# A change to a kernel

A Trainium2 kernel in Tile for eight cores. Each change is traced through the code before it is run; then its result is given, and at the end why.

## The inputs

From the reference program:

~~~python
D_MODEL = 1024
BATCH = 1
SEQ = 256
DEPTH = 4
N_MIXERS = 4
D_FF = 2816
EPS = 1e-6
MASK_VALUE = -1e30
DIL_PATTERNS = ((128, 1), (512, 4), (2048, 16))
N_GROUPS_A = len(DIL_PATTERNS)
HEADS_PER_GROUP = 8
HEAD_DIM_A = 64
ATTN_WIDTH = HEADS_PER_GROUP * HEAD_DIM_A
BAND_BLOCK = 64
CONV_WIDTH = 31
FOURIER_GROUPS = 4
FOURIER_GROUP_DIM = D_MODEL // FOURIER_GROUPS
GLA_HEADS = 4
GLA_DK = D_MODEL // 2
GLA_DV = D_MODEL
GLA_HEAD_K = GLA_DK // GLA_HEADS
GLA_HEAD_V = GLA_DV // GLA_HEADS
GLA_GATE_RANK = 16
GLA_TAU = 16.0
GLA_CHUNK = 64
N_ATTN_LAYERS = (DEPTH + 3) // 4
N_CONV_LAYERS = (DEPTH + 2) // 4
N_FOURIER_LAYERS = (DEPTH + 1) // 4
N_GLA_LAYERS = DEPTH // 4
kernel_name = "hybrid_interleaved_bidir_encoder"
F32 = jnp.float32
_drawn_inputs = setup_float32
def setup_float32(seed: int = 0) -> dict:
    key = jax.random.key(0)
    ks = iter(jax.random.split(key, 32))
    def nrm(shape, fan_in):
        return jax.random.normal(next(ks), shape, F32) * (fan_in ** -0.5)
    def gain(shape):
        return 1.0 + 0.02 * jax.random.normal(next(ks), shape, F32)
    def bias(shape, scale=0.02):
        return scale * jax.random.normal(next(ks), shape, F32)
    D = D_MODEL
    return {
        "x": jax.random.normal(next(ks), (BATCH, SEQ, D), F32),
        "norm_g": gain((DEPTH, 3, D)),
        "final_norm_g": gain((D,)),
        "ffn_w1": nrm((DEPTH, 2, D, D_FF), D),
        "ffn_w3": nrm((DEPTH, 2, D, D_FF), D),
        "ffn_w2": nrm((DEPTH, 2, D_FF, D), D_FF),
        "attn_w_qkv": nrm((N_ATTN_LAYERS, D, N_GROUPS_A * 3 * ATTN_WIDTH), D),
        "attn_w_o": nrm((N_ATTN_LAYERS, ATTN_WIDTH, D), ATTN_WIDTH),
        "conv_w_pw1": nrm((N_CONV_LAYERS, D, 2 * D), D),
        "conv_b_pw1": bias((N_CONV_LAYERS, 2 * D)),
        "conv_w_dw": nrm((N_CONV_LAYERS, CONV_WIDTH, D), CONV_WIDTH),
        "conv_b_dw": bias((N_CONV_LAYERS, D)),
        "conv_ln_g": gain((N_CONV_LAYERS, D)),
        "conv_ln_b": bias((N_CONV_LAYERS, D)),
        "conv_w_pw2": nrm((N_CONV_LAYERS, D, D), D),
        "conv_b_pw2": bias((N_CONV_LAYERS, D)),
        "fnet_w": nrm((N_FOURIER_LAYERS, D, D), D),
        "fnet_b": bias((N_FOURIER_LAYERS, D)),
        "gla_w_in": nrm((N_GLA_LAYERS, D, 2 * GLA_DK + 2 * GLA_DV), D),
        "gla_w_a1": nrm((N_GLA_LAYERS, 2, D, GLA_GATE_RANK), D),
        "gla_w_a2": nrm((N_GLA_LAYERS, 2, GLA_GATE_RANK, GLA_DK), GLA_GATE_RANK),
        "gla_b_a": bias((N_GLA_LAYERS, 2, GLA_DK), 0.1),
        "gla_norm_g": gain((N_GLA_LAYERS, GLA_DV)),
        "gla_w_o": nrm((N_GLA_LAYERS, GLA_DV, D), GLA_DV),
    }
def setup_float32(seed=0):
    import zlib
    import numpy as np
    out = dict(_drawn_inputs(seed))
    spreads = {}
    factors = {'final_norm_g': 2.773,
     'conv_b_pw1': 4.027,
     'conv_ln_g': 4.01,
     'conv_ln_b': 4.43,
     'conv_b_pw2': 2.822,
     'fnet_b': 3.279,
     'gla_b_a': 3.538,
     'gla_norm_g': 8.0}
    for name, (base, spread) in spreads.items():
        noise = np.random.default_rng([zlib.crc32(name.encode()), seed]).standard_normal(out[name].shape)
        drawn = base * np.exp(spread * noise) if base else spread * noise
        out[name] = __import__('jax').numpy.asarray(drawn.astype(out[name].dtype))
    for name, factor in factors.items():
        out[name] = (out[name] * factor).astype(out[name].dtype)
    return out
def setup_inputs():
    return {k: jnp.asarray(v).astype(jnp.bfloat16) for k, v in setup_float32(0).items()}
~~~

## The kernel

This version passes the check below. Parts that the changes do not touch are left out, as marked.

~~~python
import numpy as np
import ml_dtypes
from concourse import mybir
import concourse.bass as bass
BF = mybir.dt.bfloat16
F32 = mybir.dt.float32
U8 = mybir.dt.uint8
ACT = mybir.ActivationFunctionType
ALU = mybir.AluOpType
AX = mybir.AxisListType
GROUPS = [list(range(8))]
EPS = 1e-6
GO = [0, 2, 1]
FT = [(0, 128), (128, 128), (256, 96)]
def input_shard_spec():
    A = ("core_a", "core_b", "hbm")
    H = ("core_a", "core_b")
    return {
        "ffn_w1": (None, None, None, A),
        "ffn_w3": (None, None, None, A),
        "ffn_w2": (None, None, A, None),
        "attn_w_o": (None, A, None),
# ... lines 23 to 35 left out
def _slopes():
    s = np.exp2(-8.0 * np.arange(1, 25, dtype=np.float64) / 24).astype(np.float32)
    hi = s.astype(ml_dtypes.bfloat16).astype(np.float32)
    both = np.stack([hi, s - hi], axis=-1).reshape(3, 8, 2).transpose(1, 0, 2).reshape(8, 1, 6)
    return np.ascontiguousarray(np.broadcast_to(both, (8, 128, 6))).astype(np.float32)
def _dist():
    i = np.arange(256)[:, None]
    j = np.arange(256)[None, :]
    dist = np.abs(i - j)
    out = np.zeros((128, 2, 3, 256), dtype=np.float32)
    valid = [dist <= 64, (dist % 4) == 0, (dist % 16) == 0]
    for g in range(3):
        b = np.where(valid[g], -dist, -1e33)
        for t in range(2):
            out[:, t, g] = b[t * 128 : t * 128 + 128]
    return out.astype(ml_dtypes.bfloat16).reshape(128, 6 * 256)
def _dft():
    k = np.arange(256)
    ang = 2 * np.pi * ((k[:, None] * k[None, :]) % 256) / 256
    c = np.cos(ang) / 16
    s = np.sin(ang) / 16
    out = np.stack([c, s, -s])
    out = out.reshape(3, 2, 128, 256).transpose(2, 0, 1, 3)
    return np.ascontiguousarray(out).astype(ml_dtypes.bfloat16)
def _gla_masks():
    j = np.arange(128)[:, None]
    i = np.arange(128)[None, :]
    same = (j // 64) == (i // 64)
    return np.stack([same & (j <= i), same & (j > i)], axis=1).astype(np.uint8)
def kernel(tc, ins, outs):
    nc = tc.nc
    V, S, T, P, SP = nc.vector, nc.scalar, nc.tensor, nc.gpsimd, nc.sync
# ... lines 68 to 79 left out
    ):
        PB = {"up": 3, "y": 2, "m": 3}
        def bk(tag, name=None, dt=F32, n=512):
            return ps.tile([128, n], dt, tag=tag, bufs=PB[tag], name=name or tag)
# ... lines 84 to 86 left out
        def gate(inst, after):
            if after is not None:
                tc.add_manual_dep(
                    inst.ins, after.ins.name,
                    mybir.DependencyInfo(mybir.DependencyClass.Sync, mybir.DependencyReason.DATA),
                    reason="paced load")
        def load(dst, src, after=None):
            i = SP.dma_start(out=dst, in_=src)
            gate(i, after)
            return i
        mms, clock = [], [0.0]
        def MM(o, w, x, start, stop):
            m = T.matmul(o, w, x, start=start, stop=stop, skip_group_check=True)
            clock[0] += x.shape[-1] / 2000.0
            mms.append((clock[0], m))
            return m
        def anchor(inst, us):
            clock[0] += us
            mms.append((clock[0], inst))
        def idle(us):
            clock[0] += us
        def cost(ap):
            n = 1
            for d in ap.shape:
                n *= d
            run = ap.shape[-1] * 2
            return n * 2 / 330e3 * (2 if run < 512 else 1) + 0.1
        def halves(p, least):
            n = p[0].shape[1]
            if cost(p[1]) < least or n % 2:
                return [p]
            return [(p[0][:, a : a + n // 2], p[1][:, a : a + n // 2]) for a in (0, n // 2)]
        def paced(pieces, lo=0.0, hi=0.95, fine=True):
            pieces = [q for p in pieces for q in halves(p, 0.5 if fine else 1.0)]
            cs = [cost(p[1]) for p in pieces]
            done, k = 0.0, 0
            for p, c in zip(pieces, cs):
                f = lo + (hi - lo) * done / sum(cs)
                done += c
                while mms[k][0] < f * clock[0] and k < len(mms) - 1:
                    k += 1
                load(p[0], p[1], mms[k][1])
            mms.clear()
            clock[0] = 0.0
        def warm(n):
            w = bk("m", "warm")
            for _ in range(n):
                T.matmul(w[:, 0:128], ones[:], ones[:], start=True, stop=True, skip_group_check=True)
        feed = []
        def drip(n, inst):
            for _ in range(min(n, len(feed))):
                p = feed.pop(0)
                load(p[0], p[1], inst)
        def follow(inst, first):
            tc.add_manual_dep(
                inst.ins, first.ins.name,
                mybir.DependencyInfo(mybir.DependencyClass.NoSync, mybir.DependencyReason.DATA),
                reason="send order")
        def now(pieces):
            for p in pieces:
                load(p[0], p[1])
        ident = wp.tile([128, 128], BF, name="ident")
        ones = wp.tile([128, 128], BF, name="ones")
        V.memset(ones[:], 1.0 / 1024)
        mones = wp.tile([128, 1], BF, name="mones")
        V.memset(mones[:], -1.0 / 1024)
        xs = wp.tile([128, 2, 1024], BF, name="xs", tag="sh1")
        vec0 = wp.tile([8, 128], BF, name="vec0")
        vec1 = wp.tile([16, 128], BF, name="vec1")
        xo = wp.tile([128, 2, 128], BF, name="xo")
# ... lines 157 to 161 left out
        def load_ffn(n):
            l, k = n // 2, n % 2
            w1 = fw.tile([128, 8, 352], BF, name="w1")
            w3 = fw.tile([128, 8, 352], BF, name="w3")
            w2 = fw.tile([128, 3, 1024], BF, name="w2")
            s1 = ins["ffn_w1"][l, k].rearrange("(c p) f -> p c f", p=128)
            s3 = ins["ffn_w3"][l, k].rearrange("(c p) f -> p c f", p=128)
            ffw[n] = (w1, w3, w2)
            out = []
            for c in range(0, 8, 2):
                out.append((w1[:, c : c + 2], s1[:, c : c + 2]))
                out.append((w3[:, c : c + 2], s3[:, c : c + 2]))
            for c in range(3):
                r = min(128, 352 - c * 128)
                out.append((w2[:r, c, :], ins["ffn_w2"][l, k, c * 128 : c * 128 + r]))
            ld[n] = out
            return out
        now(load_ffn(0)[:8])
        load(xs[:, 1, :], ins["x"][0, 128:256, :])
        now(ld[0][8:])
        load(xo[:], ins["x"][0].rearrange("(t p) (r d) -> r p t d", p=128, d=128)[bass.ds(pid, 1)][0])
        slope = wp.tile([128, 6], F32, name="slope")
# ... lines 184 to 186 left out
        vec2 = wp.tile([64, 128], BF, name="vec2")
        VO = {}
        def load_vecs():
            out = []
            r = 0
            def put(nm, n, src):
                nonlocal r
                VO[nm] = r
                out.append((vec2[r : r + n, :], src))
                r += n
            put("wdw", 31, ins["conv_w_dw"][0])
            bp = ins["conv_b_pw1"].rearrange("o (t r p) -> r (o t) p", t=2, p=128)
            put("bpw1", 2, bp[bass.ds(pid, 1)].rearrange("r t p -> (r t) p"))
            put("bdw", 1, ins["conv_b_dw"][:, :])
            put("lng", 1, ins["conv_ln_g"][:, :])
            put("lnb", 1, ins["conv_ln_b"][:, :])
            put("bpw2", 1, ins["conv_b_pw2"][:, :])
            put("fb", 1, ins["fnet_b"][:, :])
            put("ba", 2, ins["gla_b_a"][0])
            put("gn", 1, ins["gla_norm_g"][:, :])
            return out
        dist = wp.tile([128, 6, 256], BF, name="dist", tag="sh2")
        sdiag = wp.tile([128, 6, 128], BF, name="sdiag")
        wqkv = wp.tile([128, 8, 576], BF, name="wqkv", tag="sh3")
        wo = wp.tile([64, 1024], BF, name="wo", tag="sh4")
        def load_attn():
            out = []
            src = ins["attn_w_qkv"][0].rearrange("(c p) (t r d) -> r t p c d", p=128, r=8, d=64)
            order = [0, 3, 1, 4, 6, 7, 2, 5, 8]
            for n, t in enumerate(order):
                out.append((wqkv[:, :, n * 64 : n * 64 + 64], src[bass.ds(pid, 1), t][0]))
            for t in range(2):
                out.append((dist[:, t * 3 : t * 3 + 3, :], c_dist[:, t * 768 : t * 768 + 768].rearrange("p (a b) -> p a b", b=256)))
            out.append((wo[:], ins["attn_w_o"][0]))
            return out
        wpw1 = wp.tile([128, 8, 256], BF, name="wpw1", tag="sh1")
        wpw2 = wp.tile([128, 8, 128], BF, name="wpw2")
        def load_conv():
            out = []
            src = ins["conv_w_pw1"][0].rearrange("(c p) (t r d) -> r t p c d", p=128, r=8, d=128)
            for t in range(2):
                out.append((wpw1[:, :, t * 128 : t * 128 + 128], src[bass.ds(pid, 1), t][0]))
            src = ins["conv_w_pw2"][0].rearrange("(c p) d -> p c d", p=128)
            for c in range(0, 8, 4):
                out.append((wpw2[:, c : c + 4], src[:, c : c + 4]))
            return out
        wf = wp.tile([128, 8, 128], BF, name="wf")
        dft = wp.tile([128, 3, 2, 256], BF, name="dft")
        def load_four():
            out = []
            src = ins["fnet_w"][0].rearrange("(c p) d -> p c d", p=128)
            for c in range(0, 8, 4):
                out.append((wf[:, c : c + 4], src[:, c : c + 4]))
            for i in range(3):
                out.append((dft[:, i], c_dft[:, i]))
            four.extend(out)
            return out
        gw = wp.tile([128, 8, 640], BF, name="gw", tag="sh3")
        ga1 = wp.tile([128, 8, 32], BF, name="ga1")
        ga2 = wp.tile([32, 256], BF, name="ga2")
        gwo = wp.tile([128, 1024], BF, name="gwo", tag="sh4")
        gmask = wp.tile([128, 2, 128], U8, name="gmask")
        def load_gla():
# ... lines 250 to 252 left out
            for n, t in enumerate(idx):
                for c in range(0, 8, 4):
                    out.append((gw[:, c : c + 4, n * 128 : n * 128 + 128], src[bass.ds(t, 1), :, c : c + 4][0]))
            for d in range(2):
                out.append((ga1[:, :, d * 16 : d * 16 + 16], ins["gla_w_a1"][0, d].rearrange("(c p) r -> p c r", p=128)))
                out.append((ga2[d * 16 : d * 16 + 16, d * 128 : d * 128 + 128], ins["gla_w_a2"][0, d]))
            out.append((gwo[:], ins["gla_w_o"][0]))
            out.append((gmask[:], c_mask[:, :, :]))
            lg_.extend(out)
            return out
        V.memset(ga2[:], 0.0)
        ones256 = wp.tile([128, 1], BF, name="ones256")
        V.memset(ones256[:], 1.0 / 256)
        mhalf = wp.tile([128, 2], F32, name="mhalf")
        V.memset(mhalf[:], -0.5)
        identf = wp.tile([128, 128], F32, name="identf")
        HALF = range(2)
        gcol = wp.tile([128, 8], F32, name="gcol")
        gown = wp.tile([128, 2, 13], F32, name="gown")
        hT, ssq, h = [None, None], [None, None], [None, None]
        for t in HALF:
            ssq[t] = ac.tile([128, 8], F32, tag=f"ssq{t}", name=f"ssq{t}")
            V.memset(ssq[t][:], EPS / 7.0)
        def initial(t):
            hT[t] = ac.tile([128, 8, 128], BF, tag=f"hT{t}", name=f"hT{t}")
            xq = ac.tile([128, 1024], BF, name="xq", bufs=1)
            def square():
                S.activation(xq[:], xs[:, t, :], ACT.Square, scale=1.0 / 32.0, accum_out=ssq[t][:, 0:1])
            if t == 0:
                square()
            pts = [bk(("y", "m")[t], "xps", BF, 1024) for _ in range(2)]
            for c in range(8):
                T.transpose(pts[c // 4][:, (c % 4) * 128 : (c % 4) * 128 + 128], xs[:, t, c * 128 : c * 128 + 128], ident[:])
            yield
            if t == 0:
                pt = bk("m", "gps", BF, 1024)
                T.transpose(pt[:, 0:8], vec0[:], ident[0:8, 0:8])
                V.tensor_copy(gcol[:], pt[:, 0:8])
                warm(5)
            for cc in range(4):
                V.tensor_scalar(hT[t][:, cc, :], pts[0][:, cc * 128 : cc * 128 + 128], gcol[:, cc : cc + 1], None, op0=ALU.mult)
                c = cc + 4
                S.activation(hT[t][:, c, :], pts[1][:, cc * 128 : cc * 128 + 128], ACT.Copy, scale=gcol[:, c : c + 1])
            if t == 0:
                V.tensor_copy(identf[:], ident[:])
            yield
            if t == 1:
                square()
            yield
        def own_state():
            pt = bk("m", "ops", BF, 1024)
            T.transpose(pt[:, 0:13], vec1[0:13, :], ident[0:13, 0:13])
            V.tensor_copy(gown[:, 0, :], pt[:, 0:13])
            V.tensor_scalar(gown[:, 1, :], pt[:, 0:13], 0.5, None, op0=ALU.mult)
            pt = bk("m", "xops", BF, 1024)
            for t in HALF:
                T.transpose(pt[:, t * 128 : t * 128 + 128], xo[:, t, :], ident[:])
            for t in HALF:
                h[t] = ac.tile([128, 128], F32, name=f"h{t}")
                V.tensor_copy(h[t][:], pt[:, t * 128 : t * 128 + 128])
        def own_g(n, half=0):
            return gown[:, half, n : n + 1]
        def rcol(parts):
            rc = ac.tile([128, 1], F32, name="rc", bufs=4)
            V.reduce_sum(rc[:], parts, AX.X)
            powed[0] = P.tensor_tensor(rc[:], rc[:], mhalf[:, 0:1], ALU.pow)
            return rc
        def brow(cols, name="rs", dt=F32):
            n = cols.shape[1]
            bp = bk("m", "bp")
            for i in range(n):
                MM(bp[:, i * 128 : i * 128 + 128], cols[:, i : i + 1].to_broadcast([128, 128]), identf[:], True, True)
            rs = ac.tile([128, n, 128], dt, name=name)
            S.copy(rs[:], bp[:, 0 : n * 128].rearrange("p (n s) -> p n s", n=n))
            return rs
        pending, early, fillers, sent, powed = [], [], [], [None], [None]
        def fill(n):
            for _ in range(min(n, len(fillers))):
                fillers.pop(0)()
        def slot(part=2):
            if pending:
                for _ in range(part):
                    if next(pending[0], None) is None:
                        pending.clear()
                        break
        def scaled(base, gi):
            hp = ac.tile([128, 128], F32, name="hp", bufs=4)
            V.tensor_scalar(hp[:], base, own_g(gi), None, op0=ALU.mult)
            return hp
        def send_state(cc, t, src, scale, base, hp, gi, sems, dst, sqd):
            hg = ac.tile([128, 128], BF, name="hg", bufs=4)
            V.scalar_tensor_tensor(hg[:], src, own_g(gi, int(scale == 0.5)), hp[:], op0=ALU.mult, op1=ALU.add)
            hn = ac.tile([128, 128], F32, tag=f"h{t}", name=f"h{t}")
            V.scalar_tensor_tensor(hn[:], src, scale, base, op0=ALU.mult, op1=ALU.add)
            sq = ac.tile([128, 128], BF, name="sq", bufs=4)
            S.activation(sq[:], hn[:], ACT.Square)
            i1 = cc.remote_dma_broadcast_einops(dst[:], hg[:], remote_sem=sems[0], repeat="R p f -> S p R f")
            sent[0] = cc.last_trigger
            yield 2
            sp = bk("m", "ss")
            MM(sp[:, 0:1], sq[:], ones[:, 0:1], True, True)
            so = ac.tile([128, 1], F32, name="so", bufs=4)
# ... lines 355 to 359 left out
        def out_tiles(t):
            dst = ac.tile([128, 8, 128], BF, tag=f"hT{t}", name=f"hT{t}")
            sqd = ac.tile([128, 8], F32, tag=f"ssq{t}", name=f"ssq{t}")
            return dst, sqd
        def evac(t, ys, rc=None):
            y = ac.tile([128, 8, 128], BF, tag=f"ys{t}", name=f"ys{t}")
            if rc is None:
                V.tensor_copy(y[:, 0:4, :], ys[0][:].rearrange("p (c s) -> p c s", c=4))
                S.copy(y[:, 4:8, :], ys[1][:].rearrange("p (c s) -> p c s", c=4))
                return y
            V.tensor_scalar(y[:, 0:4, :], ys[0][:].rearrange("p (c s) -> p c s", c=4), rc, None, op0=ALU.mult)
            S.activation(y[:, 4:8, :], ys[1][:].rearrange("p (c s) -> p c s", c=4), ACT.Copy, scale=rc)
            return y
        def reduce_send(t, y, scale, gi):
            z = ac.tile([128, 8, 128], BF, tag=f"z{t}", name=f"z{t}")
# ... lines 375 to 387 left out
        def last_send(cc, t, z, dst, sqd):
            pt = bk("m", "hps")
            MM(pt[:, 0:128], h[t][:], identf[:], True, True)
            hr = ac.tile([128, 128], F32, name="hr")
# ... lines 392 to 396 left out
            hn = ac.tile([128, 128], F32, name="hnr")
            V.scalar_tensor_tensor(hn[:], sm[:, 0:128], 0.5, hr[:], op0=ALU.mult, op1=ALU.add)
            hg = ac.tile([128, 128], BF, name="hgr")
            V.tensor_tensor(hg[:], hn[:], grow[:], ALU.mult)
            sq = ac.tile([128, 128], BF, name="sq", bufs=4)
            so = ac.tile([128, 1], F32, name="so", bufs=4)
# ... lines 403 to 410 left out
        grow = wp.tile([128, 128], F32, name="grow")
        def final_row():
            pt = bk("m", "gps2")
            MM(pt[:, 0:128], gown[:, 0, 12:13].to_broadcast([128, 128]), identf[:], True, True)
            S.copy(grow[:], pt[:, 0:128])
        def start(gen):
            next(gen)
            pending.append(gen)
        def direct_send(t, src, base, hp, gi):
            dst, sqd = out_tiles(t)
            with tc.collective(replica_groups=GROUPS, shared_outs=[dst[:], sqd[:]], sems=2, stream=f"s{t}") as cc:
                yield from send_state(cc, t, src, 1.0, base, hp, gi, cc.sems, dst, sqd)
        def out_mm(w, x, tag="y"):
            ys = [bk(tag, "y"), bk(tag, "y")]
            for d in range(2):
                MM(ys[d][:], x, w[:, d * 512 : d * 512 + 512], True, True)
            return ys
        def out_proj(t, ys, rc, scale, gi, w0=14, w1=16):
            y = evac(t, ys, rc)
            if t == 1:
                warm(w0)
                slot(1)
                warm(w1)
                slot()
            start(reduce_send(t, y, scale, gi))
        def ffn(gi, nl):
            w1, w3, w2 = ffw.pop(nl)
            def up_half(t, fi, cs):
                f0, fn = FT[fi]
                for c in cs:
                    MM(ups[fi][:fn, 0:128], w1[:, c, f0 : f0 + fn], hT[t][:, c, :], c == 0, c == 7)
                    MM(ups[fi][:fn, 128:256], w3[:, c, f0 : f0 + fn], hT[t][:, c, :], False, c == 7)
            def scale_up(fi):
                f0, fn = FT[fi]
                tt = ac.tile([128, 2, 128], BF, name="tt", bufs=4)
                if fi == 2:
                    for i in range(2):
                        V.tensor_tensor(tt[:fn, i, :], ups[fi][:fn, i * 128 : i * 128 + 128], rs[:fn, 0, :], ALU.mult)
                else:
                    V.tensor_tensor(tt[:fn], ups[fi][:fn, 0:256].rearrange("p (a s) -> p a s", a=2),
                                    rs[:fn].to_broadcast([fn, 2, 128]), ALU.mult)
                sg = ac.tile([128, 128], BF, name="sg", bufs=4)
                S.activation(sg[:fn], tt[:fn, 0, :], ACT.Silu)
                return tt, sg
            def gate_up(fi, tt, sg):
                fn = FT[fi][1]
                V.tensor_tensor(act[:fn, fi, :], sg[:fn], tt[:fn, 1, :], ALU.mult)
            def down(fi):
                f0, fn = FT[fi]
                for d in range(2):
                    MM(ys[d][:], act[:fn, fi, :], w2[:fn, fi, d * 512 : d * 512 + 512], fi == 0, fi == 2)
            for t in HALF:
                act = ac.tile([128, 3, 128], BF, name="act")
# ... lines 464 to 470 left out
                else:
                    up_half(t, 0, range(8))
                    cut = 6 if t else 3 if early else 1 if nl == 5 else 6
                    while early:
                        early.pop(0)()
                    up_half(t, 1, range(cut))
                    rs = brow(rc[:])
# ... lines 478 to 488 left out
                ys = [bk("y"), bk("y")]
                down(0)
                slot()
                gate_up(2, *s2)
                if nl == 0 and t == 0:
                    next(x1)
                fill(8)
                down(1)
                down(2)
                y = evac(t, ys)
                if nl == 0 and t == 0:
                    next(x1)
                    own_state()
                start(reduce_send(t, y, 0.5, gi))
                if nl == 0 and t == 0:
                    for q in range(6):
                        V.tensor_scalar(sdiag[:, q, :], ident[:], slope[:, q : q + 1], None, op0=ALU.mult)
        def attention(gi):
            with tc.sbuf_pool(name="mp_attn", bufs=2, reuse_waits="tile") as mp:
                sps = [[bk("up", "s00"), bk("up", "s01")], [bk("y", "s10"), bk("y", "s11")]]
                def sreg(t, o):
                    return sps[t][o // 2][:, (o % 2) * 256 : (o % 2) * 256 + 256]
                def put_bias(t):
                    for o, g in enumerate(GO):
                        for q in range(2):
                            MM(sreg(t, o), sdiag[:, g * 2 + q, :], dist[:, t * 3 + g, :], q == 0 and o != 1, False)
                qk = mp.tile([128, 4, 256], BF, name="qk", bufs=1)
                vs = mp.tile([128, 2, 192], BF, name="vs", bufs=1)
                def project(t):
                    put_bias(t)
                    s = slice(t * 128, t * 128 + 128)
                    rc = rcol(ssq[t][:])
                    ab = bk("m", "ab")
                    for c in range(8):
                        for i in range(2):
                            MM(ab[:, i * 128 : i * 128 + 128], wqkv[:, c, i * 128 : i * 128 + 128], hT[t][:, c, :], c == 0 and i == 0, c == 7)
                    rs = brow(rc[:])
                    r = rs[:, 0, :]
                    V.scalar_tensor_tensor(qk[:, 0, s], ab[:, 0:128], 0.125, r, op0=ALU.mult, op1=ALU.mult)
                    V.tensor_tensor(qk[:, 1, s], ab[:, 128:256], r, ALU.mult)
                    if t == 0:
                        slot(1)
                    cd = bk("m", "cd")
                    for c in range(8):
                        for i in range(2):
                            MM(cd[:64, i * 128 : i * 128 + 128], wqkv[:, c, 256 + i * 64 : 320 + i * 64], hT[t][:, c, :], c == 0 and i == 0, c == 7)
                    if t == 1:
                        vals(t, rc)
                    V.scalar_tensor_tensor(qk[:64, 2, s], cd[:64, 0:128], 0.125, r[:64], op0=ALU.mult, op1=ALU.mult)
                    V.tensor_tensor(qk[:64, 3, s], cd[:64, 128:256], r[:64], ALU.mult)
                    if t == 0:
                        slot()
                        vals(t, rc)
                def vals(t, rc):
                    vp = bk("m", "vp")
                    for c in range(8):
                        MM(vp[:, 0:192], hT[t][:, c, :], wqkv[:, c, 384:576], c == 0, c == 7)
                    S.activation(vs[:, t, :], vp[:, 0:192], ACT.Copy, scale=rc[:])
                project(0)
                S.preload_act_table_set("exp_and_others")
                project(1)
                for t in HALF:
                    for o, g in enumerate(GO):
                        lo, hi, a = ((0, 64, 0), (64, 128, 0), (0, 64, 2))[g]
                        MM(sreg(t, o), qk[lo:hi, a, t * 128 : t * 128 + 128], qk[lo:hi, a + 1, :], False, True)
                warm(27)
                mx, pr, sm, rls, pT, tp, op, oT = ([None, None] for _ in range(8))
                for t in HALF:
                    mx2 = mp.tile([128, 2], F32, name="mx2")
                    anchor(V.reduce_max(mx2[:, 0:1], sps[t][0][:], AX.X, negate=True), 1.0)
                    anchor(V.reduce_max(mx2[:, 1:2], sps[t][1][:, 0:256], AX.X, negate=True), 0.4)
                    mx[t] = mp.tile([128, 1], F32, name="mx")
                    V.tensor_tensor(mx[t][:], mx2[:, 0:1], mx2[:, 1:2], ALU.min)
                def exps(t):
                    pr[t] = mp.tile([128, 768], BF, name="pr")
                    sm[t] = mp.tile([128, 2], F32, name="smx")
                    anchor(S.activation(pr[t][:, 0:512], sps[t][0][:], ACT.Exp, bias=mx[t][:], accum_out=sm[t][:, 0:1]), 0.6)
                    S.activation(pr[t][:, 512:768], sps[t][1][:, 0:256], ACT.Exp, bias=mx[t][:], accum_out=sm[t][:, 1:2])
                def inverse(t):
                    rl = mp.tile([128, 1], F32, name="rl")
                    V.tensor_tensor(rl[:], sm[t][:, 0:1], sm[t][:, 1:2], ALU.add)
                    V.reciprocal(rl[:], rl[:])
                    rls[t] = rl
                def flip(t):
                    tp[t] = [bk("m", "tp0"), bk("m", "tp1")]
                    for k in range(6):
                        MM(tp[t][k // 3][:, (k % 3) * 128 : (k % 3) * 128 + 128], pr[t][:, k * 128 : k * 128 + 128], ident[:], True, True)
                def flip_out(t):
                    pT[t] = mp.tile([128, 768], BF, name="pT")
                    V.tensor_copy(pT[t][:, 0:384], tp[t][0][:, 0:384])
                    if t == 0:
                        V.tensor_copy(pT[t][:, 384:768], tp[t][1][:, 0:384])
                    else:
                        S.copy(pT[t][:, 384:768], tp[t][1][:, 0:384])
                def values(t):
                    op[t] = bk("up", "op")
                    for k in range(6):
                        g, jt = GO[k // 2], k % 2
                        MM(op[t][:64, 0:128], vs[:, jt, g * 64 : g * 64 + 64], pT[t][:, k * 128 : k * 128 + 128], k == 0, k == 5)
                    oT[t] = mp.tile([64, 128], BF, name="oT")
                    V.tensor_copy(oT[t][:], op[t][:64, 0:128])
                exps(0)
                exps(1)
                flip(0)
                warm(5)
                flip_out(0)
                inverse(0)
                inverse(1)
                values(0)
                flip(1)
                flip_out(1)
                out_proj(0, out_mm(wo, oT[0][:]), rls[0][:], 1.0, gi)
                values(1)
                warm(6)
                out_proj(1, out_mm(wo, oT[1][:], "up"), rls[1][:], 1.0, gi, 14, 14)
                warm(12)
                S.preload_act_table_set("silu_and_others")
                early.append(lambda: slot(1))
        vcol = wp.tile([128, 64], F32, name="vcol")
        diag = wp.tile([128, 31, 128], BF, name="diag", tag="sh2")
        hbg = wp.tile([128, 1], F32, name="hbg")
        def prep_vecs():
            pt = bk("m", "vps", BF, 1024)
            T.transpose(pt[:, 0:41], vec2[0:41, :], ident[0:41, 0:41])
            V.tensor_copy(vcol[:, 0:41], pt[:, 0:41])
            def one(k):
                if k % 2:
                    S.activation(diag[:, k, :], ident[:], ACT.Copy, scale=vcol[:, k : k + 1])
                else:
                    V.tensor_scalar(diag[:, k, :], ident[:], vcol[:, k : k + 1], None, op0=ALU.mult)
            for k in range(31):
                fillers.append(lambda k=k: one(k))
            o = VO["bpw1"] + 1
            V.tensor_scalar(hbg[:], vcol[:, o : o + 1], 0.5, None, op0=ALU.mult)
        def vc(nm, i=0):
            return vcol[:, VO[nm] + i : VO[nm] + i + 1]
        wab = wp.tile([128, 8, 256], BF, name="wab")
        def prep_four(units):
            for u in units:
                pt = bk("m", "abp")
                for cs in range(2):
                    for kc in range(2):
                        MM(pt[:, cs * 128 : cs * 128 + 128], dft[:, cs, kc, (u % 2) * 128 : (u % 2) * 128 + 128],
                           wf[:, u // 2 * 2 + kc, :], kc == 0, kc == 1)
                S.copy(wab[:, u, :], pt[:, 0:256])
        zpad = wp.tile([128, 286], BF, name="zpad")
        V.memset(zpad[:], 0.0)
        def conv(gi):
            with tc.sbuf_pool(name="mp_conv", bufs=2, reuse_waits="tile") as mp:
                cv, zc, zq, zb, hb, zst, zT, var, ms = ([None, None] for _ in range(9))
                def glu(t):
# ... lines 640 to 645 left out
                    ct = mp.tile([128, 2, 128], F32, name="ct")
                    V.tensor_tensor(ct[:, 1, :], up[:, 128:256], rs[:, 0, :], ALU.mult)
                    th = mp.tile([128, 128], F32, name="th")
# ... lines 649 to 652 left out
                def taps(t, a, b, ks, first):
                    for k in ks:
                        MM(cv[t][:, a:b], diag[:, k, :], zpad[:, k + t * 128 + a : k + t * 128 + b], first and k == 0, k == 30)
                def biased(t):
                    zb[t] = mp.tile([128, 128], BF, name="zb")
                    S.activation(zb[t][:], cv[t][:, 0:128], ACT.Identity, bias=vc("bdw"))
                    zq[t] = mp.tile([128, 128], BF, name="zq")
                    S.activation(zq[t][:], cv[t][:, 0:128], ACT.Square, bias=vc("bdw"))
                def stats(t):
                    zst[t] = mp.tile([128, 8, 3], F32, name="zst")
                    with tc.collective(replica_groups=GROUPS, shared_outs=[zst[t][:]], sems=1, stream=f"s{t}") as cc:
# ... lines 664 to 667 left out
                        so = mp.tile([128, 3], F32, name="zso")
# ... lines 669 to 671 left out
                    zc[t] = mp.tile([128, 128], F32, name="zc")
                    V.tensor_scalar(zc[t][:], cv[t][:, 0:128], vc("bdw"), None, op0=ALU.add)
                    return cc.last_trigger
                def moments(t):
                    ms[t] = mp.tile([128, 3], F32, name="ms")
                    V.reduce_sum(ms[t][:], zst[t][:].rearrange("p r k -> p k r"), AX.X)
                    var[t] = mp.tile([128, 1], F32, name="var")
                    V.scalar_tensor_tensor(var[t][:], ms[t][:, 0:1], ms[t][:, 2:3], ms[t][:, 1:2], op0=ALU.mult, op1=ALU.add)
                    V.tensor_scalar(var[t][:], var[t][:], 0.0, EPS, op0=ALU.max, op1=ALU.add)
                    P.tensor_tensor(var[t][:], var[t][:], mhalf[:, 0:1], ALU.pow)
                zn = [None, None]
                def center(t):
                    rows = bk("m", "lnr")
                    MM(rows[:, 0:128], ms[t][:, 0:1].to_broadcast([128, 128]), identf[:], True, True)
                    zn[t] = mp.tile([128, 128], F32, name="zn")
                    V.tensor_tensor(zn[t][:], zc[t][:], rows[:, 0:128], ALU.subtract)
                def norm(t):
                    rows = bk("m", "lnr")
                    MM(rows[:, 0:128], var[t][:].to_broadcast([128, 128]), identf[:], True, True)
                    V.tensor_tensor(zn[t][:], zn[t][:], rows[:, 0:128], ALU.mult)
                    za = mp.tile([128, 128], BF, name="za")
                    S.activation(za[:], zn[t][:], ACT.Silu, bias=vc("lnb"), scale=vc("lng"))
                    zT[t] = mp.tile([128, 8, 128], BF, name="zT")
                    hb[t] = mp.tile([128, 128], F32, name="hb2")
                    V.tensor_scalar(hb[t][:], h[t][:], vc("bpw2"), None, op0=ALU.add)
                    return za
                def gather(t, za):
                    with tc.collective(replica_groups=GROUPS, shared_outs=[zT[t][:]], sems=1, stream=f"s{t}") as cc:
                        i1 = cc.remote_dma_broadcast_einops(zT[t][:], za[:], remote_sem=cc.sems[0], repeat="R p f -> S p R f")
                        cc.wait_inc(cc.sems[0], i1, acquire=[zT[t][:]])
                    return cc.last_trigger
                def project(t):
                    pw = bk("m", "pw")
                    for c in range(8):
                        MM(pw[:, 0:128], wpw2[:, c, :], zT[t][:, c, :], c == 0, c == 7)
                    return direct_send(t, pw[:, 0:128], hb[t][:], hp[t], gi)
# ... lines 708 to 718 left out
                idle(1.0)
                taps(0, 113, 128, range(31), False)
                biased(0)
                cv[1] = bk("y", "cv")
                taps(1, 0, 128, range(12), True)
                paced(feed[:8], 0.05)
                del feed[:8]
                drip(2, stats(0))
                taps(1, 0, 128, range(12, 31), False)
                moments(0)
                biased(1)
                center(0)
                drip(1, stats(1))
                za = norm(0)
                drip(1, gather(0, za))
                hp[0] = scaled(hb[0][:], gi)
                prep_four(range(3, 6))
# ... lines 736 to 739 left out
                next(s0)
                t0 = sent[0]
                z1 = norm(1)
                prep_four(range(6, 8))
# ... lines 744 to 746 left out
                follow(t1, t0)
                drip(3, t1)
                warm(14)
                def second():
                    s1 = project(1)
                    next(s1)
                    follow(sent[0], powed[0])
                    drip(2, sent[0])
                    pending.append(s1)
                early.append(second)
        def fourier(gi):
            with tc.sbuf_pool(name="mp_four", bufs=2, reuse_waits="tile") as mp:
                vs = mp.tile([128, 2, 256], BF, name="fvs", bufs=1)
                hb, hp, rc, fo = ([None, None] for _ in range(4))
                for t in HALF:
# ... lines 762 to 771 left out
                    hb[t] = mp.tile([128, 128], F32, name="hb2")
# ... lines 773 to 782 left out
                next(g)
                drip(1, sent[0])
                warm(8)
                next(g, None)
                g = direct_send(1, fo[1][:, 0:128], hb[1][:], hp[1], gi)
                next(g)
                warm(8)
                pending.append(g)
        msk = wp.tile([128, 128], F32, name="msk")
        msx = wp.tile([128, 130], F32, name="msx")
# ... lines 793 to 795 left out
        def gla(gi):
            with tc.sbuf_pool(name="mp_gla", bufs=2, reuse_waits="tile") as mp:
                K16, QS = 1.0 / 16.0, 128.0 ** -0.5
                ops, vs, sr, ew, pm, ks, sm4, rc_, r_, lr_, qk_, zp_, rp_, vp_, qp_, sl_, rs_, cx, lx, qi = ([None, None] for _ in range(20))
                def nc4(x):
                    return x.rearrange("p (n c) -> p n c", c=64)
                def project(t):
                    rc = rc_[t]
                    lr = bk("m", "lr")
                    for c in range(8):
                        MM(lr[:32, 0:128], ga1[:, c, :], hT[t][:, c, :], c == 0, c == 7)
                    qp = bk("up", "qkp")
                    def some(cs):
                        for c in cs:
                            for i in range(2):
                                MM(qp[:, i * 128 : i * 128 + 128], gw[:, c, i * 128 : i * 128 + 128], hT[t][:, c, :], c == 0 and i == 0, c == 7)
                    some(range(4))
                    if t == 0:
                        warm(4)
                    rs = brow(rc[:])
                    some(range(4, 6))
                    if t == 0:
                        warm(4)
                        slot(1)
                    rs_[t] = rs
                    r_[t] = r = rs[:, 0, :]
                    lrs = mp.tile([32, 128], BF, name="lrs")
                    V.tensor_tensor(lrs[:], lr[:32, 0:128], r[:32], ALU.mult)
                    if t == 0:
                        slot()
                    zp_[t] = zp = bk("m", "zp")
                    for d in HALF:
                        MM(zp[:, d * 128 : d * 128 + 128], ga2[:, d * 128 : d * 128 + 128], lrs[:], True, True)
                    some(range(6, 8))
                    qp_[t] = qp
                def queries(t):
                    qk_[t] = mp.tile([128, 2, 128], F32, name="gqk")
                    V.tensor_tensor(qk_[t][:], qp_[t][:, 0:256].rearrange("p (a s) -> p a s", a=2), rs_[t][:].to_broadcast([128, 2, 128]), ALU.mult)
                def values(t, cs=range(8)):
                    if cs[0] == 0:
                        vp_[t] = bk("y", "gvp")
                    for c in cs:
                        MM(vp_[t][:, 0:256], hT[t][:, c, :], gw[:, c, 256:512], c == 0, c == 7)
                def gate_mm(t):
                    rp = bk("up", "grp")
                    for c in range(8):
                        MM(rp[:, 0:128], gw[:, c, 512:640], hT[t][:, c, :], c == 0, c == 7)
                    return rp
                def gate(t, rp):
                    rp_[t] = mp.tile([128, 128], F32, name="grr")
                    V.tensor_tensor(rp_[t][:], rp[:, 0:128], r_[t], ALU.mult)
                def gate_act(t):
                    a = mp.tile([128, 128], F32, name="gra")
                    m = mp.tile([128, 128], F32, name="grm")
                    sr[t] = mp.tile([128, 128], F32, name="gsr")
# ... lines 851 to 862 left out
                def logs(t):
                    zp = zp_[t]
                    z = mp.tile([128, 2, 128], F32, name="gz")
                    az = mp.tile([128, 2, 128], F32, name="gaz")
                    zm = mp.tile([128, 2, 128], F32, name="gzm")
# ... lines 868 to 877 left out
                def diffs(t, az, zm):
                    lg = mp.tile([128, 128], F32, name="glg")
                    V.tensor_tensor(lg[:], zm[:, 0], az[:, 0], ALU.subtract)
                    V.tensor_tensor(lx[t][:, :, 1:65], nc4(az[:, 1]), nc4(zm[:, 1]), ALU.subtract)
                    return lg
                def decay(t, lg):
                    cum = mp.tile([128, 128], F32, name="gcum")
                    df = mp.tile([128, 2, 128], F32, name="gdf")
                    sl = mp.tile([128, 2, 2, 2], F32, name="gsl")
                    ew[t] = e = mp.tile([128, 2, 2, 128], F32, name="ge")
                    ops[t] = o = mp.tile([128, 2, 2, 128], BF, name="gops")
                    c0, x4, xl = nc4(cum[:]), cx[t][:, :, 0:64], cx[t][:, :, 64:65]
                    V.tensor_tensor_scan(cum[:], msk[:], lg[:], 0.0, op0=ALU.mult, op1=ALU.add)
                    drip(2, V.tensor_tensor_scan(cx[t][:].rearrange("p n c -> p (n c)"), msx[:], lx[t][:].rearrange("p n c -> p (n c)"), 0.0, op0=ALU.mult, op1=ALU.add))
                    yield
                    V.tensor_tensor(nc4(df[:, 0, :]), c0, c0[:, :, 31:32].to_broadcast([128, 2, 64]), ALU.subtract)
# ... lines 894 to 897 left out
                    for d in HALF:
                        i = S.activation(e[:, 0, d], df[:, d], ACT.Exp, scale=K16)
                    drip(2, i)
                    yield
                    for i in (1, 0):
                        drip(1, V.tensor_tensor(o[:, i], e[:, i], qk_[t][:, i : i + 1, :].to_broadcast([128, 2, 128]), ALU.mult))
                    yield
                    P.tensor_copy(sl[:, 0], c0[:, :, 31:64:32])
                    P.tensor_tensor(sl[:, 1, :, 0:1], x4[:, :, 32:33], xl, ALU.subtract)
                    P.tensor_scalar(sl[:, 1, :, 1:2], xl, -1.0, None, op0=ALU.mult)
                    sm4[t] = mp.tile([128, 2, 2, 2], F32, name="gsm")
                    S.activation(sm4[t][:], sl[:], ACT.Exp, scale=K16)
                    yield
                def keys(t):
                    kt = bk("m", "gkt", BF, 1024)
                    for d in HALF:
                        T.transpose(kt[:, d * 128 : d * 128 + 128], ops[t][:, 1, d, :], ident[:])
                    ks[t] = mp.tile([128, 2, 128], BF, name="gks")
                    S.copy(ks[t][:], kt[:, 0:256].rearrange("p (a b) -> p a b", b=128))
                def scores():
                    sp = [bk("m", "gsp"), bk("m", "gsp")]
                    for t in HALF:
                        for d in HALF:
                            MM(sp[t][:, d * 128 : d * 128 + 128], ops[t][:, 1, d, :], ops[t][:, 0, d, :], True, True)
                    return sp
                def masked(sp):
                    for d in HALF:
                        for t in HALF:
                            V.copy_predicated(pm[t][:], gmask[:, d, :], sp[t][:, d * 128 : d * 128 + 128])
                sb = mp.tile([128, 2, 3, 256], BF, name="gsb", bufs=1)
                us = {}
                def update(d, step, tag, eng):
# ... lines 930 to 935 left out
                    if step:
                        us[d, step] = mp.tile([128, 256], F32, name=f"gust{d}{step}", bufs=1)
# ... lines 938 to 943 left out
                def state(d, step):
                    nck = (step, 3 - step)[d]
                    V.scalar_tensor_tensor(sb[:, d, step, :], sb[:, d, step - 1, :], sm4[nck // 2][:, d, nck % 2, 1:2], us[d, step][:], op0=ALU.mult, op1=ALU.add)
                def across(t):
                    qi[t] = mp.tile([128, 2, 2, 64], BF, name="gqi")
                    for d, nl in (((0, 1), (1, 0), (1, 1)), ((0, 0), (0, 1), (1, 0)))[t]:
                        q, w = ops[t][:, 0, d, nl * 64 : nl * 64 + 64], sm4[t][:, d, nl, 0:1]
                        if t == 0:
                            P.tensor_scalar(qi[t][:, d, nl, :], q, w, None, op0=ALU.mult)
                        else:
                            S.activation(qi[t][:, d, nl, :], q, ACT.Copy, scale=w)
                def values_out(t):
                    vs[t] = mp.tile([128, 256], BF, name="gvs")
                    S.activation(vs[t][:], vp_[t][:, 0:256], ACT.Copy, scale=rc_[t][:])
                S.preload_act_table_set("natural_log_exp_and_others")
                rc_[0] = rcol(ssq[0][:])
                gns = mp.tile([128, 1], F32, name="gns", bufs=1)
                V.tensor_scalar(gns[:], vc("gn"), QS, None, op0=ALU.mult)
                for t in HALF:
                    cx[t] = mp.tile([128, 2, 65], F32, name="gcx")
                    lx[t] = mp.tile([128, 2, 65], F32, name="glx")
                    V.memset(lx[t][:, :, 0:1], 0.0)
                    pm[t] = mp.tile([128, 128], BF, name="gpm")
# ... lines 967 to 1004 left out
                next(g0)
                next(g1)
                state(0, 1)
                update(1, 0, "up", S)
                update(1, 1, "y", V)
                across(0)
                update(0, 2, "up", S)
                sp = scores()
                for g in (g0, g1, g0, g1):
                    next(g)
                across(1)
                next(g0)
                next(g1)
                state(1, 1)
                state(1, 2)
                state(0, 2)
                masked(sp)
                warm(18)
                op, ro, og = [None, None], [None, None], [None, None]
                def outputs(t):
                    op[t] = bk("up", "gop")
                    for hf in range(2):
                        MM(op[t][:, hf * 128 : hf * 128 + 128], vs[t][:, hf * 128 : hf * 128 + 128], pm[t][:], True, False)
                        mm = []
                        for nck in (2 * t, 2 * t + 1):
                            if nck > 0:
                                mm.append((0, nck - 1, nck % 2))
                            if nck < 3:
                                mm.append((1, 2 - nck, nck % 2))
                        for i, (d, step, nl) in enumerate(mm):
                            MM(op[t][:, hf * 128 + nl * 64 : hf * 128 + nl * 64 + 64], sb[:, d, step, hf * 128 : hf * 128 + 128],
                               qi[t][:, d, nl, :], False, i == len(mm) - 1 or mm[i + 1][2] != nl)
                o2 = [mp.tile([128, 2, 128], BF, name="go2") for _ in HALF]
                so = bk("m", "gso")
                def squares(t):
                    S.activation(o2[t][:], op[t][:, 0:256].rearrange("p (a s) -> p a s", a=2), ACT.Square)
                outputs(0)
                outputs(1)
                squares(0)
                squares(1)
                warm(9)
                for t in HALF:
                    for hf in range(2):
                        MM(so[:, t : t + 1], o2[t][:, hf, :], ones256[:], hf == 0, hf == 1)
                for t in HALF:
                    og[t] = mp.tile([128, 128], BF, name="gog")
                    V.scalar_tensor_tensor(og[t][:], op[t][:, 0:128], gns[:], sr[t][:], op0=ALU.mult, op1=ALU.mult)
                sob = mp.tile([128, 2], F32, name="gsob")
                V.tensor_scalar(sob[:], so[:, 0:2], QS * QS, EPS, op0=ALU.mult, op1=ALU.add)
                P.tensor_tensor(sob[:], sob[:], mhalf[:], ALU.pow)
                out_proj(0, out_mm(gwo, og[0][:]), sob[:, 0:1], 1.0, gi)
                out_proj(1, out_mm(gwo, og[1][:], "up"), sob[:, 1:2], 1.0, gi, 16, 14)
                S.preload_act_table_set("silu_and_others")
                early.append(lambda: slot(1))
                final_row()
        warm(29)
        for _ in initial(0):
            pass
        ffn(1, 0)
        paced(load_attn(), 0.0, 0.85, False)
        attention(2)
        paced(load_ffn(1) + load_ffn(2)[:4] + load_vecs(), 0.0, 0.85, False)
        prep_vecs()
        ffn(3, 1)
        cl = load_conv()
        paced(ld[2][4:] + cl[:2], 0.0, 0.95, False)
        ffn(4, 2)
        paced(cl[2:] + load_four() + load_ffn(3)[:2])
        feed.extend(ld[3][2:] + load_ffn(4)[:4])
        conv(5)
        mms.clear()
        clock[0] = 0.0
        ffn(6, 3)
        paced(feed + ld[4][2:] + load_ffn(5)[:4], 0.1)
        ffn(7, 4)
        paced(ld[5][4:] + load_ffn(6)[:4])
        feed.clear()
        feed.extend(ld[6][4:])
        fourier(8)
        mms.clear()
        clock[0] = 0.0
        ffn(9, 5)
        paced(feed + load_gla()[:4], 0.1)
        feed.clear()
        ffn(10, 6)
        paced(lg_[4:], 0.0)
        feed.extend(load_ffn(7))
        gla(11)
        assert not feed
        ffn(12, 7)
        warm(20)
        slot(1)
        slot()
        fo = ac.tile([128, 2, 8, 128], BF, name="fo", bufs=1)
        for t in HALF:
            rc = rcol(ssq[t][:])
            V.tensor_scalar(fo[:, t, 0:6, :], hT[t][:, 0:6, :], rc[:], None, op0=ALU.mult)
            S.activation(fo[:, t, 6:8, :], hT[t][:, 6:8, :], ACT.Copy, scale=rc[:])
            SP.dma_start(out=out[0, t * 128 : t * 128 + 128, :], in_=fo[:, t].rearrange("p r d -> p (r d)"))
~~~

## The check

Each version is built for the chip and then run in the instruction-level simulator with its race detector on. The run must end, and the outputs must be finite and agree with the reference within bounds. A version can fail by a data race, a semaphore race, a deadlock, NaN or inf, wrong values, a read of memory that it has not written, or a refusal by the build. The simulator fills memory that was never written with NaN and refuses most reads of bytes that still belong to an earlier tile. Tile gives a tile its slot at its first write; tiles of one tag take their slots in the order in which the code first writes them, while other ready work may be reordered; a deadlock over slots is found when the kernel is built.

## Change 1, to the kernel above

~~~diff
--- before.py
+++ after.py
@@ -1061,9 +1061,10 @@
         for _ in initial(0):
             pass
         ffn(1, 0)
-        paced(load_attn(), 0.0, 0.85, False)
+        la = load_attn()
+        paced(la[:-1], 0.0, 0.85, False)
         attention(2)
-        paced(load_ffn(1) + load_ffn(2)[:4] + load_vecs(), 0.0, 0.85, False)
+        paced(la[-1:] + load_ffn(1) + load_ffn(2)[:4] + load_vecs(), 0.2, 0.88, False)
         prep_vecs()
         ffn(3, 1)
         cl = load_conv()
~~~

### Trace

1. The diff, in order.
   - First hunk line: `la = load_attn()` names the list of load pairs, and `paced(la[:-1], 0.0, 0.85, False)` issues all of them but the last, before `attention(2)`.
   - Second hunk line: the call after `attention(2)` puts `la[-1:]` in front of `load_ffn(1)`, `load_ffn(2)[:4]` and `load_vecs()`, and its window becomes 0.2 to 0.88. Touched: one SBUF tile, the SP load queue, and the pacing anchors. No PSUM bank, semaphore count or shape is edited.

2. Which pair is `la[-1]`? `load_attn` appends nine `wqkv` pieces (t over `order`, n = 0 to 8), then two `dist` pieces, and last `out.append((wo[:], ins["attn_w_o"][0]))`. The list has 12 entries. `la[:-1]` holds entries 0 to 10, and `la[-1:]` is the one-entry list holding `wo`. The slice is legal and concatenates with the other lists.

3. Do the operands that stay keep their loads? First piece: n = 0 writes `wqkv[:, :, 0:64]`. Middle: n = 4 writes columns 256 to 320. Last: n = 8 writes 512 to 576. Then `dist[:, 0:3, :]` and `dist[:, 3:6, :]`. All are traced before `attention(2)`, so `put_bias` and `project` read written bytes. This part closes on the unchanged append order.

4. Does the moved load keep its form? `cost` for [64, 1024] is 65536 * 2 / 330e3 + 0.1, about 0.497 with a run of 2048 bytes. That is below the 1.0 of `fine=False`, so `halves` returns it whole: one DMA of 64 partitions by 1024 bf16. Legality is unchanged.

5. Who reads `wo`, and when? In `attention`, `out_proj(0, out_mm(wo, oT[0][:]), ...)` comes after `flip_out(1)`, and `out_proj(1, out_mm(wo, oT[1][:], "up"), ...)` after `values(1)`. `out_mm` runs `MM(ys[d][:], x, w[:, d * 512 : d * 512 + 512], True, True)` for d = 0 and 1. Four matmuls therefore take `wo` columns 0 to 512 and 512 to 1024 as moving operand. All four are traced inside `attention(2)`.

6. Is there another writer of `wo` before them? The printed code has only the allocation `wo = wp.tile([64, 1024], BF, name="wo", tag="sh4")`, with no memset, and the load pair. The other tile of tag `sh4` is `gwo`, first written through `load_gla` far later. Hence neither `wo` nor its tag-mate supplies bytes at the slot by then.

7. Could the tracker order the late load ahead of the reads? Dependencies follow the order in which instructions are traced. The matmuls come first, so the DMA is a write after a read and must follow all four. Its window begins at 0.2 of the attention clock, but `load(p[0], p[1], mms[k][1])` only adds a wait on an attention instruction. An early anchor cannot undo the write-after-read order, so a reading in which the weight arrives early through pacing is closed.

8. Does that ordering create a cycle in its own right? The DMA waits for the anchor matmul and for the readers, while the readers have no traced producer to wait for. No printed line makes a reader wait for this DMA. The slot is given at first write, however, and here the first access is a read. The access is invalid whether it is met while the slot is resolved or when the simulator reaches the bytes.

9. Remaining places. `load_ffn(1)` still precedes `ffn(3, 1)`, and `load_vecs()` still precedes `prep_vecs()`, so `w1`, `w3`, `w2`, `vec2` and `VO` are produced before use. Shifting the window from 0.0–0.85 to 0.2–0.88 changes only the anchors in `mms`, all from already traced work; `k < len(mms) - 1` bounds the index. The later `gwo` reuse comes after both the `wo` reads and the late DMA.

10. Weighing. The certain fault on every schedule is the first `out_mm(wo, oT[0][:])`, which reads all of `wo` before any instruction writes it. NaN reaching the projection would be a consequence of the same read, and ranks behind it because the read of unwritten memory is itself a failure. A refusal or a stuck slot at build is a weaker alternative that rests on builder behaviour. The forecast is a failure as a read of memory never written.

Verdict before the run: it reads memory that it has not written, or goes out of bounds (chance of passing: 2 in 100).

### Result

The version read memory that it had not written, or went out of bounds.

~~~text
concourse.bass_interp.WorkerFailure: Worker process crashed during simulation: 3 (exit code 1), 4 (exit code 1), 5 (exit code 1), 6 (exit code 1), 7 (exit code 1), 8 (exit code 1)
Worker 3 raised RuntimeError: Attempt to read data for sbuf tensor wo_147 (id: 21) accessed memory that's uninitialized
(The other workers' errors are in this exception's `raised`, and on stderr.)
~~~

## Trying a fix

Steps 5 to 7 found it: `wo_147` in the message is the tile `wo`, read by `out_mm` in `attention(2)` before its only load is traced. The printed message names workers 3 to 8. The load must be traced before `out_proj(0, ...)`; inside `attention` keeps it late.

~~~diff
--- before.py
+++ after.py
@@ -546,4 +546,5 @@
                     S.activation(vs[:, t, :], vp[:, 0:192], ACT.Copy, scale=rc[:])
                 project(0)
+                drip(1, mms[-1][1])
                 S.preload_act_table_set("exp_and_others")
                 project(1)
@@ -1064,6 +1065,7 @@
         la = load_attn()
         paced(la[:-1], 0.0, 0.85, False)
+        feed.extend(la[-1:])
         attention(2)
-        paced(la[-1:] + load_ffn(1) + load_ffn(2)[:4] + load_vecs(), 0.2, 0.88, False)
+        paced(load_ffn(1) + load_ffn(2)[:4] + load_vecs(), 0.2, 0.88, False)
         prep_vecs()
         ffn(3, 1)
~~~

The one pair in `feed` is issued after `project(0)`, behind its last matmul, and all four reads of `wo` are traced later, so they wait for it. `feed` is empty again before it is extended for `conv`. `gwo` still follows in tag `sh4`. The new risk is a cycle on the SP queue, but the anchor needs only loads traced earlier, so the risk is small. No space or count changes. Chance of passing: 92 in 100.

The patched version passed the check.

The run confirms that `wo`, loaded before its readers, cures the fault; the patched version was not run on a chip. It gives up issuing `wo` with the pieces after `attention(2)`; the 0.2 to 0.88 window stays. The wait on `mms[-1][1]` is pacing, and no hunk was tested alone. "the anchor needs only loads traced earlier" is false: the anchor, a matmul of `vals`, also reads `hT[0]`, which `reduce_send` and the peers' sends fill.

## Why change 1 failed

Tile takes dependencies from the order in which instructions are traced, so a read waits only for writes traced before it. Before the change, the whole list of `load_attn` was issued ahead of `attention(2)`, and that place alone protected the reads of `wo`. A chip would be harmed too: the code orders the reads before the load, so the projection would multiply whatever SBUF held there (not run).

The trace in hindsight. Steps 5, 6 and 7 decided it, and they hold. The result settles the doubt left in steps 8 and 10: the build accepted a first access that is a read, and the simulator refused it at the bytes. Step 7's rule of traced order rests on Tile's dependency tracking rather than on a printed line of the kernel. The patched version bears it out: with the load traced inside `attention`, ahead of `out_mm`, the check passes.

To carry over. When a load is moved to a later place in a Tile kernel, find every traced read of the bytes that it supplies and check that the load is still traced before the first one; a pacing anchor on earlier work cannot bring it forward.
